# A change to a kernel

A Trainium2 kernel in Tile. Each change is traced through the code before it is run; then its result is given, and at the end why.

## The inputs

From the reference program:

~~~python
D_MODEL = 1024
BATCH = 1
SEQ = 256
DEPTH = 2
GRID_W = 64
CTX_LEN = 256
N_MIXERS = 3
EPS = 1e-6
ROPE_BASE = 10000.0
Q_BLOCK = 128
N_MOD = 6
MLA_HEADS = 8
MLA_NOPE = 128
MLA_ROPE = 64
MLA_V = 128
MLA_Q_RANK = 384
MLA_KV_RANK = 256
HG_HEADS = 8
HG_DK = D_MODEL // HG_HEADS
HG_DV = D_MODEL // HG_HEADS
HG_CHUNK = 64
DF_HEADS = 8
DF_DQK = D_MODEL // (2 * DF_HEADS)
DF_DV = 2 * DF_DQK
D_FF = -(-(8 * D_MODEL) // (3 * 256)) * 256
N_MLA = (DEPTH + N_MIXERS - 1) // N_MIXERS
N_HG = (DEPTH + N_MIXERS - 2) // N_MIXERS
N_DF = DEPTH // N_MIXERS
A_HEADS = 8
A_KV_HEADS = 2
A_GROUP = A_HEADS // A_KV_HEADS
A_HEAD_DIM = 64
A_WIDTH = A_HEADS * A_HEAD_DIM
A_KV_WIDTH = A_KV_HEADS * A_HEAD_DIM
A_SCALE = A_HEAD_DIM ** -0.5
ROPE_THETA = 10000.0
ROPE_FREQS = A_HEAD_DIM // 4
B_GROUPS = 4
B_WIDTH = D_MODEL // 2
B_GROUP_DIM = B_WIDTH // B_GROUPS
POOL_WINDOWS = (2, 4, 8, 16)
EVEN_IN = A_WIDTH + 2 * A_KV_WIDTH + B_WIDTH
EVEN_OUT = A_WIDTH + B_WIDTH
C_HEADS = 16
def setup_inputs(seed=0):
    out = dict(first_inputs(seed))
    for name, value in second_inputs(seed + 1).items():
        if name != "x":
            out[name + "_2"] = value
    return out
def setup_inputs(seed=0):
    import zlib
    import numpy as np
    out = dict(_drawn_inputs(seed))
    spreads = {}
    factors = {'norm1_w': 4.713,
     'norm2_w': 5.658,
     'mla_q_norm_w': 8.0,
     'mla_kv_norm_w': 8.0,
     'mla_qn_w': 8.0,
     'mla_qr_w': 8.0,
     'mla_kn_w': 8.0,
     'mla_kr_w': 8.0,
     'hg_o_norm_w': 25.567,
     'a_q_gain_2': 64.0,
     'a_k_gain_2': 63.711,
     'na_rel_bias_2': 27.593,
     'moe_b_group_2': 64.0,
     'moe_b_expert_2': 58.384,
     'ctx_2': 4.573,
     'c_ctx_2': 5.497,
     'ada_b_2': 8.0,
     'norm_mix_g_2': 6.349,
     'norm_ffn_g_2': 8.0,
     'pool_w_2': 4.028,
     'pool_scale_2': 8.0,
     'odd_w_in_2': 3.927,
     'odd_w_out_2': 3.906,
     'moe_w_group_2': 6.681,
     'moe_w_expert_2': 6.608,
     'moe_w1_2': 6.276,
     'moe_w3_2': 5.834,
     'moe_w2_2': 5.814}
    for name, (base, spread) in spreads.items():
        noise = np.random.default_rng([zlib.crc32(name.encode()), seed]).standard_normal(out[name].shape)
        drawn = base * np.exp(spread * noise) if base else spread * noise
        out[name] = jnp.asarray(drawn.astype(out[name].dtype))
    for name, factor in factors.items():
        out[name] = (out[name] * factor).astype(out[name].dtype)
    return out
~~~

## The kernel

This version passes the check below. Parts that the changes do not touch are left out, as marked.

~~~python
import math
from contextlib import ExitStack, contextmanager
import numpy as np
import concourse.bass as bass
import concourse.tile as tile
from concourse import mybir
F32 = mybir.dt.float32
F32R = mybir.dt.float32r
I32 = mybir.dt.int32
AF = mybir.ActivationFunctionType
ALU = mybir.AluOpType
AX = mybir.AxisListType
PSUM = bass.MemoryType.PSUM
P = 128
D = 1024
NC = 8
T = 512
S = 256
# ... lines 19 to 31 left out
        return np.ascontiguousarray(np.concatenate(self.parts, axis=1))
# ... lines 33 to 42 left out
def consts():
# ... lines 44 to 68 left out
    ang = np.concatenate([ar, ar, ac, ac], -1).T
    ang = np.concatenate([ang, ang], 0)
# ... lines 71 to 84 stand in the diff
    c.add("e32", np.tile(np.arange(32, dtype=f), (P, 1)))
    c.add("d32", np.tile(32 - np.arange(32, dtype=f), (P, 1)))
# ... lines 87 to 102 left out
def pack(w, mc):
    k, m = w.shape
    kc = k // P
    return np.ascontiguousarray(
        w.reshape(kc, P, m // (P * mc), mc * P).transpose(2, 1, 0, 3).reshape(m // (P * mc), P, kc * mc * P)
    )
# ... lines 109 to 141 left out
def layout(i):
# ... lines 143 to 151 left out
    a["x1"] = np.ascontiguousarray(np.concatenate([feat(i["ctx"][0]), feat(i["x"][0])], 2))
    a["ctx2"] = np.ascontiguousarray(feat(i["ctx_2"][0]))
# ... lines 154 to 160 stand in the diff
    a["mla_uk"] = pack(np.ascontiguousarray(w[:, :, :128]).reshape(256, 1024), 8)
    a["mla_uv"] = pack(np.ascontiguousarray(w[:, :, 128:]).reshape(256, 1024), 8)
    a["mla_o"] = pack(i["mla_w_o"][0], 2)
# ... lines 164 to 198 left out
class Net:
    def __init__(self, tc, I, out, cat, sat, ctx, stages=99, tap=None):
        self.tc, self.nc, self.I, self.out = tc, tc.nc, I, out
# ... lines 202 to 205 left out
        self.cpool = pool("cpool", 1)
        self.sm = pool("sm", 16)
# ... lines 208 to 214 stand in the diff
    def dense(self, name):
        tc = self.tc
        with tc.tile_pool(name=f"ck{name}", bufs=self.CK) as self.ck:
            with tc.tile_pool(name=f"w{name}", bufs=2) as self.wpool:
                yield
# ... lines 220 to 227 left out
    def c(self, name):
        o, n = self.cat[name]
        return self.cst[:, o : o + n]
    def s(self, name):
        o, n = self.sat[name]
        return self.sml[:, o : o + n]
    def chunk(self, dt=F32, shape=(P, 512), name="ck"):
        return self.ck.tile(list(shape), dt, tag="ck", name=name)
# ... lines 236 to 238 left out
    def ps(self, name="ps"):
        return self.psum.tile([P, 512], F32, tag="ps", name=name)
    def raw(self, key, pool=None):
        if key in self.ready:
# ... lines 243 to 251 left out
    def split_w(self, key):
        r = self.raw(key)
# ... lines 254 to 256 left out
        self.nc.scalar.copy(h, r)
        self.nc.vector.tensor_tensor(l, r, h.bitcast(F32), op=ALU.subtract)
        return h, l
    def tick(self, n=1):
        for _ in range(n):
# ... lines 262 to 270 stand in the diff
        self.nc.scalar.copy(h[:, :n], src)
        (eng or self.nc.vector).tensor_tensor(l[:, :n], src, h[:, :n].bitcast(F32), op=ALU.subtract)
        return h, l
    def mm3(self, out, w, a, start, stop):
        mm = self.nc.tensor.matmul
        mm(out, w[0], a[0], start=start, stop=False)
        mm(out, w[0], a[1], start=False, stop=False)
        mm(out, w[1], a[0], start=False, stop=stop)
    def linear(self, keys, kc, mc, acts, sl, consume, first=0):
        n = sl.stop - sl.start
        for u, key in enumerate(keys):
            h, l = self.split_w(key)
            hv = h.rearrange("p (k m) -> p k m", k=kc)
            lv = l.rearrange("p (k m) -> p k m", k=kc)
            for m in range(mc):
                ps = self.ps()
                ms = slice(m * P, (m + 1) * P)
                for k in range(kc):
                    self.mm3(
                        ps[:, :n],
                        (hv[:, k, ms], lv[:, k, ms]),
                        (acts[k][0][:, sl], acts[k][1][:, sl]),
                        k == 0,
# ... lines 294 to 301 stand in the diff
        r = self.chunk(name="r")[:rows, :n]
        q = self.chunk(name="q")[:rows, :n]
# ... lines 304 to 310 left out
    def full_rstd(self, chunks, n):
        nc = self.nc
        s1 = self.ps("s1")
        for k, x in enumerate(chunks):
            sq = self.chunk(name="sq")
            nc.scalar.activation(sq[:, :n], x, AF.Square)
            j = k % 4
            nc.tensor.matmul(s1[32 * j : 32 * j + 32, :n], self.c("ones")[:, :32], sq[:, :n], start=k < 4, stop=k >= 4)
        e = self.chunk(name="s1s")
        nc.scalar.copy(e[:, :n], s1[:, :n])
        nt = n // P
        s2 = self.ps("s2")
        for t in range(nt):
            nc.tensor.matmul(
# ... lines 325 to 330 stand in the diff
                s3[:, t * P : (t + 1) * P],
                y[:, t : t + 1].broadcast_to([P, P]),
                self.c("ident"),
                start=True,
                stop=True,
# ... lines 336 to 341 stand in the diff
        st = self.sm.tile([P, 3, 32], F32, tag="rq", name="rq", bufs=2)
        v, y, q = (st[:, i, :n] for i in range(3))
        V.tensor_scalar(v, src, ninv, EPS, op0=ALU.mult, op1=ALU.add)
# ... lines 345 to 353 left out
    def modulated(self, mod, normw, m_shift, m_scale, segs, sl, keep=False):
        nc = self.nc
        n = sl.stop - sl.start
        A = self.sm.tile([P, 16], F32, tag="modA", name="modA", bufs=2)
# ... lines 358 to 368 left out
        for k in range(NC):
# ... lines 370 to 381 left out
            out.append(t if keep else self.split(t[:, :n], n, eng))
        return out
    def gated_add(self, k, ps, mod, m, segs, sl):
        for cs, row in segs:
            x = self.X[:, k, sl.start + cs.start : sl.start + cs.stop]
            self.nc.vector.scalar_tensor_tensor(
                x, ps[:, cs], self.m(mod, m, row)[:, k : k + 1], x, op0=ALU.mult, op1=ALU.add
            )
# ... lines 390 to 395 stand in the diff
        nc.sync.dma_start(self.sml[:], I["smalls"])
        nc.sync.dma_start(self.cst[:], I["consts"])
        nc.sync.dma_start(self.X[:], I["x1"])
        self.selr = self.cpool.tile([P, 4, P], F32R, name="selr")
        nc.scalar.copy(self.selr[:], self.raw(("sel",)).rearrange("p (a b) -> p a b", a=4))
# ... lines 401 to 410 left out
    def ada(self, blk, l, bias, banks=range(3)):
        nc = self.nc
        name = "ada1" if blk == 0 else "ada2"
# ... lines 414 to 419 stand in the diff
                for j in range(4):
                    nc.tensor.matmul(
                        ps[32 * j : 32 * j + 32, :],
                        self.cs[:, blk, k, :],
# ... lines 424 to 430 left out
            nc.scalar.copy(e[:], ps[:])
            tp = self.ps("adat")
            for b in range(4):
                nc.tensor.transpose(tp[:, b * P : (b + 1) * P], e[:, b * P : (b + 1) * P], self.c("ident"))
            tv = tp[:].rearrange("p (b j r) -> p r j b", b=4, j=4)
            for row in range(2):
                nc.vector.tensor_tensor(
                    mod[:, row].rearrange("p (j b) -> p j b", j=4),
                    tv[:, row],
# ... lines 440 to 445 stand in the diff
        self.nc.scalar.activation(sq[:, :n], src, AF.Square)
        return sq[:, :n]
    def sum_row(self, ps, j, r, sq, start, stop, half=False, n=512):
        w = self.c("halfcol" if half else "onecol")[:, 31 - r : 63 - r]
        self.nc.tensor.matmul(ps[32 * j : 32 * j + 32, :n], w, sq, start=start, stop=stop)
    def spread(self, R, j, r, n=512):
        ps = self.ps("spread")
        w = self.selr[32 * j : 32 * j + 32, r, :]
        self.nc.tensor.matmul(ps[:, :n], w, R[0][32 * j : 32 * j + 32, :n], start=True, stop=False)
        self.nc.tensor.matmul(ps[:, :n], w, R[1][32 * j : 32 * j + 32, :n], start=False, stop=True)
        return ps
    def rows_rstd(self, ps, col, rows=P, n=512):
        r = self.rstd(ps[:rows, :n], self.c("ninv")[:rows, col : col + 1], rows, n)
        h = self.chunk(F32R, name="rh")
        l = self.chunk(F32R, name="rl")
        self.nc.scalar.copy(h[:rows, :n], r)
        self.nc.vector.tensor_tensor(l[:rows, :n], r, h[:rows, :n].bitcast(F32), op=ALU.subtract)
        return h, l
    def rope(self, t):
        nc = self.nc
        x = t[:, S:T]
        ps = self.ps("rot")
        nc.tensor.matmul(ps[:, :S], self.c("rot"), x, start=True, stop=True)
        y = self.chunk(name="ry")
        nc.vector.tensor_tensor(y[:, :S], ps[:, :S], self.c("sin"), op=ALU.mult)
        nc.vector.tensor_tensor(x, x, self.c("cos"), op=ALU.mult)
        nc.vector.tensor_tensor(x, x, y[:, :S], op=ALU.add)
    def softmax(self, ps, nk, scale):
        nc = self.nc
        st = self.small(4)
# ... lines 476 to 483 left out
    def turned(self, p, nk):
        nc = self.nc
        tp = self.ps("tp")
        for kc in range(nk // P):
            nc.tensor.transpose(tp[:, kc * P : (kc + 1) * P], p[:, kc * P : (kc + 1) * P], self.c("ident"))
# ... lines 489 to 491 left out
    def attend(self, units):
        held = []
        def finish(stage):
            for u in held:
                if u[0] == stage:
# ... lines 497 to 499 left out
                    else:
                        u[1][3](u[2])
                        held.remove(u)
                    return
        for i, u in enumerate(units):
            ps = u[0]()
            held.append([0, u, self.softmax(ps, u[1], u[2])])
            if i >= self.AHEAD:
# ... lines 508 to 513 stand in the diff
            finish(1)
# ... lines 515 to 580 stand in the diff
                        cur["o"] = self.ps("o")
                    o = cur["o"]
                    for kc in range(nk // P):
                        nc.tensor.matmul(
                            o[:, qc * P : (qc + 1) * P],
                            V[kc][h // 4][:, (h % 4) * P : (h % 4 + 1) * P],
                            pt[:, kc * P : (kc + 1) * P],
                            start=kc == 0,
                            stop=kc == nk // P - 1,
# ... lines 590 to 597 left out
    def token_major(self, key, kc, acts, nh, width, tcs=range(4)):
        h, l = self.split_w(key)
        hv = h.rearrange("p (k m) -> p k m", k=kc)
        lv = l.rearrange("p (k m) -> p k m", k=kc)
        per = 512 // width
        out, at = [], 0
        for t in tcs:
            ts = slice(t * P, (t + 1) * P)
            row = []
            for n in range(nh):
                ns = slice(n * width, (n + 1) * width)
                if at % per == 0:
                    ps, e = self.ps(), self.chunk(name="tm")
                o = slice(at % per * width, (at % per + 1) * width)
                for k in range(kc):
                    self.mm3(
                        ps[:, o],
                        (acts[k][0][:, ts], acts[k][1][:, ts]),
                        (hv[:, k, ns], lv[:, k, ns]),
                        k == 0,
                        k == kc - 1,
                    )
                row.append(e[:, o])
# ... lines 621 to 626 stand in the diff
        nc, I = self.nc, self.I
        n = sl.stop - sl.start
        for g, (h0, nh) in enumerate(HID):
            U, held = [], []
            def take(k, ps):
# ... lines 632 to 634 left out
                p1 = held.pop()
# ... lines 636 to 653 left out
    def lower_bounds(self, pool):
# ... lines 655 to 663 left out
        nc.vector.reciprocal(sm, sm)
# ... lines 665 to 670 stand in the diff
    def hgrn_(self, a, mod, hpool):
        nc, I = self.nc, self.I
        lb, om = self.lower_bounds(hpool)
        mk = hpool.tile([P, 8, P], mybir.dt.uint8, name="mk")
        nc.vector.tensor_copy(mk[:], self.raw(("masks",)).rearrange("p (a b) -> p a b", a=8))
        zero = hpool.tile([P, 1], F32, name="zero")
        nc.vector.memset(zero[:], 0.0)
        lat = slice(S, T)
        O, G = [], []
        sums = self.psum.tile([P, 512], F32, tag="ps", name="osum")
        for hp in range(4):
# ... lines 682 to 684 left out
            fc, kc, fl, kl = ([self.chunk(name=nm) for _ in range(2)] for nm in ("fc", "kc", "fl", "kl"))
# ... lines 686 to 690 left out
            def take_z(d):
                def take(k, ps):
                    i = d * 8 + hp * 2 + k
                    o_, l_ = om[:, i : i + 1], lb[:, i : i + 1]
                    ks = slice(k * S, (k + 1) * S)
                    ft, kt = self.chunk(name="f"), self.chunk(name="k")
                    nc.scalar.activation(ft[:], ps[:], AF.Sigmoid)
                    nc.scalar.activation(kt[:], ps[:], AF.Sigmoid, scale=-1.0)
                    nc.vector.tensor_scalar(fl[d][:, ks], ft[:, S:], o_, l_, op0=ALU.mult, op1=ALU.add)
                    nc.vector.tensor_scalar(kl[d][:, ks], kt[:, S:], o_, None, op0=ALU.mult)
                    nc.vector.tensor_scalar(fc[d][:, ks], ft[:, :S], o_, l_, op0=ALU.mult, op1=ALU.add)
                    nc.vector.tensor_scalar(kc[d][:, ks], kt[:, :S], o_, None, op0=ALU.mult)
                return take
            self.linear([("hg_in", base + 1)], 8, 2, a, slice(0, T), take_z(0))
            self.linear([("hg_in", base + 2)], 8, 2, a, slice(0, T), take_z(1))
            self.linear([("hg_in", base)], 8, 2, a, lat, take_q)
# ... lines 707 to 814 stand in the diff
            rb = self.spread(R, hp, 0)
            ot = O[hp]
            nc.vector.scalar_tensor_tensor(ot[:], ot[:], self.s("on"), rb[:], op0=ALU.mult, op1=ALU.mult)
            nc.gpsimd.tensor_tensor(ot[:], ot[:], G[hp][:], op=ALU.mult)
            h, lo = self.split(ot[:])
            for k in range(2):
                ks = slice(k * S, (k + 1) * S)
                A.append((h[:, ks], lo[:, ks]))
# ... lines 823 to 831 left out
    def even(self, a, mod, segs, sl):
        nc, I = self.nc, self.I
        cnt = [self.chunk(name="cnt") for _ in range(2)]
        for i in range(2):
            nc.sync.dma_start(cnt[i][:], I["cnts"][:, i * 512 : (i + 1) * 512])
        Q, K, U, V = [], [], [], []
        sums, tok = self.ps("sums"), self.ps("tok")
        def take(k, ps):
            t = self.chunk(name="eq")
            if k < 4:
# ... lines 842 to 872 stand in the diff
        A = [None] * 8
        pw = self.split_w(("pool_w", 0))
        for g, w in enumerate((2, 4, 8, 16)):
            m = self.chunk(name="mean")
            for q in range(2):
# ... lines 878 to 880 left out
                step, n = 1, 272
                while step < w:
                    n -= step
                    nc.gpsimd.tensor_tensor(nxt[:, :n], cur[:, :n], cur[:, step : step + n], op=ALU.add)
                    cur, nxt = nxt, cur
                    step *= 2
                c1 = cnt[g // 2][:, (g % 2) * S : (g % 2 + 1) * S]
# ... lines 888 to 900 stand in the diff
        units, cur = [], {}
        for c in range(4):
            for qc in range(4):
                for kv in range(2):
                    nk = S if qc < 2 else T
                    hs = slice(64 * kv, 64 * kv + 64)
                    def scores(c=c, hs=hs, qs=slice(qc * P, (qc + 1) * P), nk=nk):
                        ps = self.ps("sc")
                        nc.tensor.matmul(ps[:, :nk], Q[c][hs, qs], K[0][hs, :nk], start=True, stop=True)
                        return ps
                    def apply(pt, c=c, qc=qc, kv=kv, hs=hs, nk=nk):
# ... lines 912 to 914 left out
                        for kc in range(nk // P):
                            nc.tensor.matmul(
                                o[hs, qc * P : (qc + 1) * P],
                                V[0][:, kc * P + 64 * kv : kc * P + 64 * kv + 64],
                                pt[:, kc * P : (kc + 1) * P],
                                start=kc == 0,
                                stop=kc == nk // P - 1,
                            )
                        if qc == 3 and kv == 1:
                            A[c] = self.split(o[:])
                    units.append((scores, nk, scale[:, qc * 8 + c * 2 + kv : qc * 8 + c * 2 + kv + 1], apply))
        self.attend(units)
        self.linear(
            [("ev_out", u) for u in range(4)], 8, 2, A, sl, lambda k, ps: self.gated_add(k, ps, mod, 2, segs, sl)
        )
    def odd(self, a, mod):
        nc, I = self.nc, self.I
        lat = slice(S, T)
        Q, K, V = [], [], []
        def take_q(k, ps):
            if k % 2 == 0:
                Q.append(self.chunk(name="oq"))
            nc.scalar.mul(Q[-1][:, (k % 2) * S : (k % 2 + 1) * S], ps[:, :S], 0.125)
# ... lines 938 to 945 left out
        A = []
        units, cur = [], {}
        for c in range(8):
            for qc in range(2):
                for hh in range(2):
                    hs = slice(64 * hh, 64 * hh + 64)
                    def scores(c=c, qc=qc, hh=hh, hs=hs):
                        if qc == 0:
                            b = cur[c, hh] = self.chunk(name="bias")
                            nc.sync.dma_start(b[:], I["bias"][c, :, hh * 512 : (hh + 1) * 512])
                        ps = self.ps("sc")
                        qs = slice((c % 2) * S + qc * P, (c % 2) * S + (qc + 1) * P)
                        nc.tensor.matmul(ps[:], Q[c // 2][hs, qs], K[c][hs, :], start=True, stop=True)
                        nc.vector.tensor_tensor(
                            ps[:, S:T], ps[:, S:T], cur[c, hh][:, qc * S : (qc + 1) * S], op=ALU.add
                        )
                        return ps
# ... lines 963 to 995 left out
    def moe(self, l, kept, mod, segs, sl, after):
        nc, I, tc = self.nc, self.I, self.tc
        n = sl.stop - sl.start
        TC = n // P
        G = 2 if n == T else 4
# ... lines 1001 to 1005 left out
        ps = self.ps("lg")
# ... lines 1007 to 1010 left out
        tp = self.ps("lgt")
        for t in range(TC):
            nc.tensor.transpose(tp[:, t * 36 : (t + 1) * 36], lg[:36, t * P : (t + 1) * P], self.c("ident")[:36, :36])
# ... lines 1014 to 1020 left out
        V, ACT = nc.vector, nc.scalar
        bc = lambda t, m: t.unsqueeze(2).broadcast_to([P, TC, m])
# ... lines 1023 to 1065 left out
            nc.tensor.matmul(pp[:, 256:288], self.c("ones"), both[:, u], start=u == 0, stop=u == TC - 1)
# ... lines 1067 to 1092 left out
                    nc.tensor.transpose(tp[:, c * P : (c + 1) * P], kept[k][:, t * P : (t + 1) * P], self.c("ident"))
# ... lines 1094 to 1138 left out
                k = self.sm.tile([P, 8], F32, tag="ks", name="ks", bufs=4)
# ... lines 1140 to 1190 left out
                nc.tensor.transpose(tp[:, c * P : (c + 1) * P], u[:, c * P : (c + 1) * P], self.c("ident"))
# ... lines 1192 to 1236 left out
        kt, kr = keys(0.0)
        nxt = [0]
        total = self.RING + self.ring2.bufs
        first = len([k for k in order if k in self.ready])
        def static(g):
            def get(nm, x, half):
                i = nxt[0]
                key = (f"moe_{nm}", l, g * G + x, half)
# ... lines 1245 to 1266 left out
        with tc.For_i(0, r, 1):
            kt, kr = keys(lo_t[:])
# ... lines 1269 to 1283 left out
    def run(self):
        nc, tc, I = self.nc, self.tc, self.I
# ... lines 1286 to 1289 left out
        with self.dense("a"):
# ... lines 1291 to 1295 left out
            self.background += [
# ... lines 1297 to 1301 left out
            self.pace = 1
            self.mla(a, m0, whole, al)
# ... lines 1304 to 1318 stand in the diff
                return
            a = self.modulated(m1, "norm2_1", 3, 4, latent, lat)
            self.ffn(1, a, m1, latent, lat)
# ... lines 1322 to 1332 stand in the diff
            self.moe(0, h, n0, whole, al, [("od_in", 4 + u) for u in range(4)] + [("od_in", u) for u in range(2)])
            self.tap("x_moe0", self.X[:])
        if self.stages < 7:
            return
        with self.dense("b"):
            a = self.modulated(n1, "nmix_1", 0, 1, whole, al)
            self.odd(a, n1)
            self.tap("x_odd", self.X[:])
# ... lines 1341 to 1354 left out
def kernel(**inputs):
# ... lines 1356 to 1359 left out
    I = {
# ... lines 1361 to 1369 left out
~~~

## The check

Each version is built for the chip and then run in the instruction-level simulator with its race detector on. The run must end, and the outputs must be finite and agree with the reference within bounds. A version can fail by a data race, a semaphore race, a deadlock, NaN or inf, wrong values, a read of memory that it has not written, or a refusal by the build. The simulator fills memory that was never written with NaN and refuses most reads of bytes that still belong to an earlier tile. Tile gives a tile its slot at its first write; tiles of one tag take their slots in the order in which the code first writes them, while other ready work may be reordered; a deadlock over slots is found when the kernel is built.

## Change 1, to the kernel above

~~~diff
--- before.py
+++ after.py
@@ -71,14 +71,14 @@
     c.add("cos", np.cos(ang).astype(f))
     c.add("sin", np.sin(ang).astype(f))
     c.add("tri", np.triu(np.ones((P, P), f), 1))
-    n = np.ones((P, 4), f)
-    n[:, 0] = 1.0
-    n[0:32, 0], n[32:64, 0], n[64:96, 0] = 1 / 384, 1 / 256, 1 / 128
-    n[:, 1] = 1 / 128
+    n = np.ones((P, 5), f)
+    n[:, 0] = 1 / 256
+    n[:32, 1], n[32:, 1] = 1 / 384, 1 / 128
+    n[:, 2] = 1 / 128
     for j in range(4):
-        n[32 * j + 2 : 32 * j + 4, 1] = 1 / 64
-    n[:, 2] = 1 / 64
+        n[32 * j + 2 : 32 * j + 4, 2] = 1 / 64
     n[:, 3] = 1 / 128
+    n[:, 4] = 1 / 64
     c.add("ninv", n)
     c.add("iota", np.tile(np.arange(256, dtype=f), (P, 1)))
     c.add("slot", (np.arange(16)[None] * P + np.arange(P)[:, None]).astype(f))
@@ -154,7 +154,7 @@
     a["ada1"] = np.ascontiguousarray(i["ada_w"])
     a["ada2"] = np.ascontiguousarray(i["ada_w_2"])
     w = i["mla_w_in"][0]
-    a["mla_in"] = pack(np.concatenate([w, w[:, 640:704]], 1), 2)
+    a["mla_in"] = pack(np.concatenate([w[:, 384:704], w[:, 640:704], w[:, :384]], 1), 2)
     w = i["mla_w_uq"][0].reshape(384, 8, 192)
     a["mla_uq"] = pack(np.concatenate([w[:, :, :128].reshape(384, 1024), w[:, :, 128:].reshape(384, 512)], 1), 4)
     w = i["mla_w_ukv"][0].reshape(256, 8, 256)
@@ -208,7 +208,7 @@
         self.ring = pool("ring", self.RING)
         self.psum = pool("psum", 8, space=PSUM)
         self.ring2 = None
-        self.ready, self.background = {}, []
+        self.ready, self.background, self.side, self.due = {}, [], [], []
         self.load_consts()
     RING = 6
     @contextmanager
@@ -262,9 +262,26 @@
             if self.background:
                 if next(self.background[0], self) is self:
                     self.background.pop(0)
-    def drain(self, name=None):
-        while self.background:
+    def need(self, key, bank):
+        while len(self.mods[key]) <= bank or self.half_done[key]:
             self.tick()
+    def later(self, n, fn):
+        self.due.append([n, fn])
+    def step(self):
+        for d in self.due:
+            d[0] -= 1
+        while self.due and self.due[0][0] <= 0:
+            self.due.pop(0)[1]()
+        if self.side and next(self.side[0], self) is self:
+            self.side.pop(0)
+    def flush(self):
+        while self.due:
+            self.due.pop(0)[1]()
+    def finish_side(self, ticks=0):
+        while self.side:
+            if next(self.side[0], self) is self:
+                self.side.pop(0)
+            self.tick(ticks)
     def split(self, src, n=512, eng=None):
         h = self.chunk(F32R, name="h")
         l = self.chunk(F32R, name="l")
@@ -294,8 +311,9 @@
                         k == kc - 1,
                     )
                 consume(first + u * mc + m, ps)
+                self.step()
             self.tick(self.pace)
-    pace = 0
+    pace = fill = 0
     def rstd(self, src, ninv, rows=P, n=512):
         nc = self.nc
         v = self.chunk(name="v")[:rows, :n]
@@ -325,6 +343,7 @@
                 s2[:, t : t + 1], e[:, t * P : (t + 1) * P], self.c("ones4")[:, 0:1], start=True, stop=True
             )
         y = self.rsqrt(s2[:, :nt], 1.0 / D, nt)
+        self.tick(self.fill)
         s3 = self.ps("s3")
         for t in range(nt):
             nc.tensor.matmul(
@@ -336,6 +355,7 @@
             )
         r = self.chunk(name="rs")
         nc.scalar.copy(r[:, :n], s3[:, :n])
+        self.tick(self.fill)
         return r[:, :n]
     def rsqrt(self, src, ninv, n):
         V = self.nc.vector
@@ -390,6 +410,7 @@
     def load_consts(self):
         nc, I = self.nc, self.I
         self.mods = {(b, l): [] for b in range(2) for l in range(2)}
+        self.half_done = {k: False for k in self.mods}
         self.cst = self.cpool.tile(list(I["consts"].shape), F32, name="cst")
         self.sml = self.cpool.tile(list(I["smalls"].shape), F32, name="sml")
         self.X = self.cpool.tile([P, NC, T], F32, name="X")
@@ -414,6 +435,7 @@
         for n in banks:
             mod = self.cpool.tile([P, 2, 16], F32, name=f"mod{blk}{l}{n}")
             self.mods[blk, l].append(mod)
+            self.half_done[blk, l] = True
             ps = self.ps("ada")
             for k in range(NC):
                 r = self.raw((name, l, slice(k * P, (k + 1) * P), slice(n * 2048, (n + 1) * 2048)))
@@ -440,6 +462,7 @@
                     self.s(bias)[:, n * 16 : (n + 1) * 16].rearrange("p (j b) -> p j b", j=4),
                     op=ALU.add,
                 )
+            self.half_done[blk, l] = False
             yield
     def square(self, src, n=512):
         sq = self.chunk(name="sq")
@@ -508,6 +531,7 @@
                 finish(0)
             if i >= self.AHEAD + 1:
                 finish(1)
+            self.step()
             self.tick(self.pace)
         while held:
             finish(0)
@@ -515,66 +539,88 @@
     AHEAD = 3
     def mla(self, a, mod, segs, sl):
         nc, I = self.nc, self.I
-        raws, sums = [], self.ps("sums")
-        place = [(0, True, False), (0, False, False), (0, False, True), (1, True, False), (1, False, True), (2, True, True)]
+        scaled = lambda t, w, rb: nc.vector.scalar_tensor_tensor(t[:], t[:], w, rb[:], op0=ALU.mult, op1=ALU.mult)
+        raws, ckv, cq = {}, [], []
+        s_kv, s_q = self.ps("skv"), self.ps("sq")
         def take(k, ps):
-            t = self.chunk(name="cq")
+            t = raws[k] = self.chunk(name="cq")
             nc.scalar.copy(t[:], ps[:])
-            raws.append(t)
-            j, st, sp = place[k]
-            self.sum_row(sums, j, 0, self.square(ps[:]), st, sp)
+            sq = self.square(ps[:])
+            if k < 2:
+                self.later(1, lambda: self.sum_row(s_kv, 0, 0, sq, k == 0, k == 1))
+            elif k == 2:
+                self.later(1, lambda: self.sum_row(s_q, 1, 0, sq, True, True))
+            else:
+                self.later(1, lambda: self.sum_row(s_q, 0, 0, sq, k == 3, k == 5))
+            if k == 2:
+                R = self.rows_rstd(s_kv, 0, 32)
+                def go():
+                    rb = self.spread(R, 0, 0)
+                    for i in range(2):
+                        scaled(raws[i], self.s("cq")[:, 3 + i : 4 + i], rb)
+                        ckv.append(self.split(raws[i][:]))
+                self.later(2, go)
         self.linear([("mla_in", u) for u in range(3)], 8, 2, a, sl, take)
-        R = self.rows_rstd(sums, 0, 96)
-        cn = []
-        for j, ks in ((0, (0, 1, 2)), (1, (3, 4)), (2, (5,))):
-            rb = self.spread(R, j, 0)
-            for k in ks:
-                w = self.s("cq")[:, k : k + 1] if k < 5 else self.s("kr")
-                nc.vector.scalar_tensor_tensor(raws[k][:], raws[k][:], w, rb[:], op0=ALU.mult, op1=ALU.mult)
-                if k < 5:
-                    cn.append(self.split(raws[k][:]))
-        KR = raws[5]
-        self.rope(KR)
-        KN, sums = [], self.ps("sums")
+        self.flush()
+        RQ = self.rows_rstd(s_q, 1, 64)
+        def cq_go():
+            rb = self.spread(RQ, 0, 0)
+            for i in range(3):
+                scaled(raws[3 + i], self.s("cq")[:, i : i + 1], rb)
+                cq.append(self.split(raws[3 + i][:]))
+        def kr_go():
+            scaled(raws[2], self.s("kr"), self.spread(RQ, 1, 0))
+            self.rope(raws[2])
+        self.later(4, cq_go)
+        self.later(7, kr_go)
+        KR = raws[2]
+        KN, s_k = [], self.ps("sk")
         def take(k, ps):
             t = self.chunk(name="kn")
             nc.scalar.copy(t[:], ps[:])
             KN.append(t)
-            self.sum_row(sums, k % 4, k // 4, self.square(ps[:]), k < 4, k >= 4)
-        self.linear([("mla_uk", 0)], 2, 8, cn[3:], sl, take)
-        RK = self.rows_rstd(sums, 3)
-        Q, sums = [], self.ps("sums")
+            sq = self.square(ps[:])
+            self.later(1, lambda: self.sum_row(s_k, k % 4, k // 4, sq, k < 4, k >= 4))
+        self.linear([("mla_uk", 0)], 2, 8, ckv, sl, take)
+        self.flush()
+        RK = self.rows_rstd(s_k, 3)
+        Q, s_q2 = [], self.ps("sq2")
         def take(k, ps):
             t = self.chunk(name="q")
             nc.scalar.copy(t[:], ps[:])
             Q.append(t)
             sq = self.square(ps[:])
             if k < 8:
-                self.sum_row(sums, k % 4, k // 4, sq, k < 4, False)
+                self.later(1, lambda: self.sum_row(s_q2, k % 4, k // 4, sq, k < 4, False))
             else:
-                self.sum_row(sums, k - 8, 2, sq, False, True, half=True)
-        self.linear([("mla_uq", u) for u in range(3)], 3, 4, cn[:3], sl, take)
-        for k in range(8):
-            rb = self.spread(RK, k % 4, k // 4)
-            nc.vector.scalar_tensor_tensor(KN[k][:], KN[k][:], self.s("kn"), rb[:], op0=ALU.mult, op1=ALU.mult)
-        R = self.rows_rstd(sums, 1)
-        V = self.token_major(("mla_uv", 0), 2, cn[3:], 2, 512)
-        for k in range(12):
-            rb = self.spread(R, k % 4, k // 4) if k < 8 else self.spread(R, k - 8, 3)
-            w = self.s("qn") if k < 8 else self.s("qr")
-            nc.vector.scalar_tensor_tensor(Q[k][:], Q[k][:], w, rb[:], op0=ALU.mult, op1=ALU.mult)
-            if k >= 8:
+                self.later(1, lambda: self.sum_row(s_q2, k - 8, 2, sq, False, True, half=True))
+        self.linear([("mla_uq", u) for u in range(3)], 3, 4, cq, sl, take)
+        self.flush()
+        RN = self.rows_rstd(s_q2, 2)
+        V = self.token_major(("mla_uv", 0), 2, ckv, 2, 512)
+        def prepare(h):
+            if h > 7:
+                return
+            scaled(KN[h], self.s("kn"), self.spread(RK, h % 4, h // 4))
+            scaled(Q[h], self.s("qn"), self.spread(RN, h % 4, h // 4))
+            if h % 2 == 0:
+                k = 8 + h // 2
+                scaled(Q[k], self.s("qr"), self.spread(RN, h // 2, 3))
                 self.rope(Q[k])
+        prepare(0)
+        prepare(1)
         scale = 1.0 / math.sqrt(192)
         O, units, cur = [], [], {}
         for h in range(8):
             for qc in range(4):
                 nk = S if qc < 2 else T
-                def scores(h=h, qs=slice(qc * P, (qc + 1) * P), nk=nk):
+                def scores(h=h, qc=qc, qs=slice(qc * P, (qc + 1) * P), nk=nk):
                     hs = slice(64 * (h % 2), 64 * (h % 2) + 64)
                     ps = self.ps("sc")
                     nc.tensor.matmul(ps[:, :nk], Q[h][:, qs], KN[h][:, :nk], start=True, stop=False)
                     nc.tensor.matmul(ps[:, :nk], Q[8 + h // 2][hs, qs], KR[hs, :nk], start=False, stop=True)
+                    if qc == 0:
+                        prepare(h + 2)
                     return ps
                 def apply(pt, h=h, qc=qc, nk=nk):
                     if qc == 0:
@@ -621,6 +667,7 @@
                 at += 1
                 if at % per == 0:
                     self.nc.scalar.copy(e[:], ps[:])
+                    self.step()
             out.append(row)
         return out
     def ffn(self, l, a, mod, segs, sl):
@@ -665,6 +712,115 @@
         nc.vector.tensor_tensor(lb, e1, sm, op=ALU.mult)
         nc.vector.tensor_scalar(om, lb, -1.0, 1.0, op0=ALU.mult, op1=ALU.add)
         return lb, om
+    def hg_chain(self, hp, q, fc, kc, fl, kl, V, O, sums, mk, zero):
+        nc = self.nc
+        zr = zero[:].broadcast_to([P, S - 1])
+        decs = []
+        for k in range(2):
+            ks = slice(k * S, (k + 1) * S)
+            kf, ff, kb, fb = kc[0][:, ks], fc[0][:, ks], kc[1][:, ks], fc[1][:, ks]
+            dec = self.chunk(name="dec")
+            nc.vector.tensor_tensor_scan(dec[:, S - 2 :: -1], ff[:, S - 1 : 0 : -1], zr, 1.0, op0=ALU.mult, op1=ALU.add)
+            nc.vector.tensor_tensor_scan(dec[:, S + 1 : T], fb[:, 0 : S - 1], zr, 1.0, op0=ALU.mult, op1=ALU.add)
+            nc.gpsimd.tensor_tensor(dec[:, 0 : S - 1], dec[:, 0 : S - 1], kf[:, 0 : S - 1], op=ALU.mult)
+            nc.gpsimd.tensor_copy(dec[:, S - 1 : S], kf[:, S - 1 : S])
+            nc.gpsimd.tensor_tensor(dec[:, S + 1 : T], dec[:, S + 1 : T], kb[:, 1:S], op=ALU.mult)
+            nc.gpsimd.tensor_copy(dec[:, S : S + 1], kb[:, 0:1])
+            decs.append(dec)
+        Tf, Tb = fl
+        Kf, Kb = kl
+        Qf, Qb = self.chunk(name="Qf"), self.chunk(name="Qb")
+        qt, kt = q, self.chunk(name="kt")
+        nc.vector.tensor_tensor(kt[:], Kf[:], Kb[:], op=ALU.add)
+        nc.vector.tensor_tensor(Qf[:], q[:], Tf[:], op=ALU.mult)
+        nc.vector.tensor_tensor(Qb[:], q[:], Tb[:], op=ALU.mult)
+        yield
+        att, far = self.chunk(name="att"), self.chunk(name="far")
+        mul = lambda e, o, i: e.tensor_tensor(o, o, i, op=ALU.mult)
+        for lev in range(9):
+            nqt, nkt = qt, kt
+            if lev < 8:
+                h = 1 << lev
+                blk = lambda t: t[:].rearrange("p (b s h) -> p b s h", s=2, h=h)
+                nqt, nkt = self.chunk(name="qt"), self.chunk(name="kt")
+                nc.scalar.copy(blk(nqt)[:, :, 1], blk(Qf)[:, :, 1])
+                nc.scalar.copy(blk(nqt)[:, :, 0], blk(Qb)[:, :, 0])
+                nc.scalar.copy(blk(nkt)[:, :, 0], blk(Kf)[:, :, 0])
+                nc.scalar.copy(blk(nkt)[:, :, 1], blk(Kb)[:, :, 1])
+                nb = T // (2 * h)
+                tv = lambda t: t[:, : 2 * nb].rearrange("p (b s) -> p b s", s=2)
+                bc = lambda t, side: tv(t)[:, :, side : side + 1].broadcast_to([P, nb, h])
+                mul(nc.vector, blk(Qf)[:, :, 1], bc(Tf, 0))
+                mul(nc.vector, blk(Qb)[:, :, 0], bc(Tb, 1))
+                if lev < 7:
+                    mul(nc.gpsimd, blk(Kf)[:, :, 0], bc(Tf, 1))
+                    mul(nc.vector, blk(Kb)[:, :, 1], bc(Tb, 0))
+                    nf, nb_ = self.chunk(name="Tf"), self.chunk(name="Tb")
+                    nc.vector.tensor_tensor(nf[:, :nb], tv(Tf)[:, :, 0], tv(Tf)[:, :, 1], op=ALU.mult)
+                    nc.vector.tensor_tensor(nb_[:, :nb], tv(Tb)[:, :, 0], tv(Tb)[:, :, 1], op=ALU.mult)
+                    Tf, Tb = nf, nb_
+            ps = self.ps("att")
+            for k in range(2):
+                for t in range(2):
+                    s_ = 1 - t if lev == 8 else t
+                    nc.tensor.matmul(
+                        ps[:, (2 * k + t) * P : (2 * k + t + 1) * P],
+                        kt[:, k * S + s_ * P : k * S + (s_ + 1) * P],
+                        qt[:, k * S + t * P : k * S + (t + 1) * P],
+                        start=True,
+                        stop=True,
+                    )
+            if lev == 0:
+                nc.vector.tensor_copy(att[:], ps[:])
+            elif lev < 8:
+                nc.vector.copy_predicated(
+                    att[:].rearrange("p (a b) -> p a b", a=4),
+                    mk[:, lev, :].unsqueeze(1).broadcast_to([P, 4, P]),
+                    ps[:].rearrange("p (a b) -> p a b", a=4),
+                )
+            else:
+                nc.scalar.copy(far[:], ps[:])
+            qt, kt = nqt, nkt
+            if lev == 0:
+                ktok = []
+                for dec in decs:
+                    tp = self.ps("ktp")
+                    for j in range(4):
+                        nc.tensor.transpose(tp[:, j * P : (j + 1) * P], dec[:, j * P : (j + 1) * P], self.c("ident"))
+                    x = self.chunk(name="ktok")
+                    nc.scalar.copy(x[:], tp[:])
+                    ktok.append(x)
+            elif lev == 1:
+                sp = self.ps("st")
+                for k in range(2):
+                    for d in range(2):
+                        for t in range(2):
+                            nc.tensor.matmul(
+                                sp[:, (2 * k + d) * P : (2 * k + d + 1) * P],
+                                ktok[k][:, (2 * d + t) * P : (2 * d + t + 1) * P],
+                                V[t][0][:, k * P : (k + 1) * P],
+                                start=t == 0,
+                                stop=t == 1,
+                            )
+                states = self.chunk(name="states")
+                nc.scalar.copy(states[:], sp[:])
+            yield
+        o = self.ps("ho")
+        for k in range(2):
+            es = slice(k * P, (k + 1) * P)
+            for t in range(2):
+                os_ = slice((2 * k + t) * P, (2 * k + t + 1) * P)
+                mm = nc.tensor.matmul
+                mm(o[:, os_], V[2 + t][0][:, es], att[:, os_], start=True, stop=False)
+                mm(o[:, os_], states[:, 2 * k * P : (2 * k + 1) * P], Qf[:, os_], start=False, stop=False)
+                mm(o[:, os_], states[:, (2 * k + 1) * P : (2 * k + 2) * P], Qb[:, os_], start=False, stop=False)
+                mm(o[:, os_], V[3 - t][0][:, es], far[:, os_], start=False, stop=True)
+        ot = self.chunk(name="ot")
+        nc.scalar.copy(ot[:], o[:])
+        O.append(ot)
+        sq = self.square(o[:])
+        yield
+        self.sum_row(sums, hp, 0, sq, True, True)
     def hgrn(self, a, mod):
         with self.tc.tile_pool(name="hgp", bufs=1) as hp:
             self.hgrn_(a, mod, hp)
@@ -707,108 +863,9 @@
             V = self.token_major(("hg_in", base + 3), 8, a, 1, 256)
             self.linear([("hg_in", base + 4)], 8, 2, a, lat, take_g)
             G.append(g)
-            states = []
-            for k in range(2):
-                ks = slice(k * S, (k + 1) * S)
-                kf, ff, kb, fb = kc[0][:, ks], fc[0][:, ks], kc[1][:, ks], fc[1][:, ks]
-                dec = self.chunk(name="dec")
-                nc.vector.tensor_tensor_scan(
-                    dec[:, S - 2 :: -1], ff[:, S - 1 : 0 : -1], zero[:].broadcast_to([P, S - 1]), 1.0, op0=ALU.mult, op1=ALU.add
-                )
-                nc.vector.tensor_tensor_scan(
-                    dec[:, S + 1 : T], fb[:, 0 : S - 1], zero[:].broadcast_to([P, S - 1]), 1.0, op0=ALU.mult, op1=ALU.add
-                )
-                nc.gpsimd.tensor_tensor(dec[:, 0 : S - 1], dec[:, 0 : S - 1], kf[:, 0 : S - 1], op=ALU.mult)
-                nc.gpsimd.tensor_copy(dec[:, S - 1 : S], kf[:, S - 1 : S])
-                nc.gpsimd.tensor_tensor(dec[:, S + 1 : T], dec[:, S + 1 : T], kb[:, 1:S], op=ALU.mult)
-                nc.gpsimd.tensor_copy(dec[:, S : S + 1], kb[:, 0:1])
-                tp = self.ps("ktp")
-                for j in range(4):
-                    nc.tensor.transpose(tp[:, j * P : (j + 1) * P], dec[:, j * P : (j + 1) * P], self.c("ident"))
-                kt = self.chunk(name="ktok")
-                nc.scalar.copy(kt[:], tp[:])
-                sp = self.ps("st")
-                for d in range(2):
-                    for t in range(2):
-                        nc.tensor.matmul(
-                            sp[:, d * P : (d + 1) * P],
-                            kt[:, (2 * d + t) * P : (2 * d + t + 1) * P],
-                            V[t][0][:, k * P : (k + 1) * P],
-                            start=t == 0,
-                            stop=t == 1,
-                        )
-                st = self.chunk(name="state")
-                nc.scalar.copy(st[:, :S], sp[:, :S])
-                states.append(st)
-            v3 = lambda t: t[:].rearrange("p (k t) -> p k t", k=2)
-            Tf, Tb = fl
-            Kf, Kb = kl
-            Qf, Qb = self.chunk(name="Qf"), self.chunk(name="Qb")
-            qt, kt = q, self.chunk(name="kt")
-            nc.gpsimd.tensor_tensor(kt[:], Kf[:], Kb[:], op=ALU.add)
-            nc.vector.tensor_tensor(Qf[:], q[:], Tf[:], op=ALU.mult)
-            nc.vector.tensor_tensor(Qb[:], q[:], Tb[:], op=ALU.mult)
-            att = self.chunk(name="att")
-            far = self.chunk(name="far")
-            for lev in range(9):
-                if lev:
-                    h = 1 << (lev - 1)
-                    qt, kt = self.chunk(name="qt"), self.chunk(name="kt")
-                    blk = lambda t: t[:].rearrange("p (b s h) -> p b s h", s=2, h=h)
-                    nc.scalar.copy(blk(qt)[:, :, 1], blk(Qf)[:, :, 1])
-                    nc.scalar.copy(blk(qt)[:, :, 0], blk(Qb)[:, :, 0])
-                    nc.scalar.copy(blk(kt)[:, :, 0], blk(Kf)[:, :, 0])
-                    nc.scalar.copy(blk(kt)[:, :, 1], blk(Kb)[:, :, 1])
-                ps = self.ps("att")
-                for k in range(2):
-                    for t in range(2):
-                        s_ = 1 - t if lev == 8 else t
-                        nc.tensor.matmul(
-                            ps[:, (2 * k + t) * P : (2 * k + t + 1) * P],
-                            kt[:, k * S + s_ * P : k * S + (s_ + 1) * P],
-                            qt[:, k * S + t * P : k * S + (t + 1) * P],
-                            start=True,
-                            stop=True,
-                        )
-                if lev == 0:
-                    nc.vector.tensor_copy(att[:], ps[:])
-                elif lev < 8:
-                    nc.vector.copy_predicated(
-                        att[:].rearrange("p (a b) -> p a b", a=4),
-                        mk[:, lev, :].unsqueeze(1).broadcast_to([P, 4, P]),
-                        ps[:].rearrange("p (a b) -> p a b", a=4),
-                    )
-                else:
-                    nc.scalar.copy(far[:], ps[:])
-                if lev:
-                    nb = T // (2 * h)
-                    tv = lambda t: t[:, : 2 * nb].rearrange("p (b s) -> p b s", s=2)
-                    bc = lambda t, side: tv(t)[:, :, side : side + 1].broadcast_to([P, nb, h])
-                    mul = lambda e, o, i: e.tensor_tensor(o, o, i, op=ALU.mult)
-                    mul(nc.vector, blk(Qf)[:, :, 1], bc(Tf, 0))
-                    mul(nc.vector, blk(Qb)[:, :, 0], bc(Tb, 1))
-                    if lev < 8:
-                        mul(nc.gpsimd, blk(Kf)[:, :, 0], bc(Tf, 1))
-                        mul(nc.gpsimd, blk(Kb)[:, :, 1], bc(Tb, 0))
-                        nf, nb_ = self.chunk(name="Tf"), self.chunk(name="Tb")
-                        nc.vector.tensor_tensor(nf[:, :nb], tv(Tf)[:, :, 0], tv(Tf)[:, :, 1], op=ALU.mult)
-                        nc.vector.tensor_tensor(nb_[:, :nb], tv(Tb)[:, :, 0], tv(Tb)[:, :, 1], op=ALU.mult)
-                        Tf, Tb = nf, nb_
-            o = self.ps("ho")
-            for k in range(2):
-                es = slice(k * P, (k + 1) * P)
-                for t in range(2):
-                    os_ = slice((2 * k + t) * P, (2 * k + t + 1) * P)
-                    mm = nc.tensor.matmul
-                    mm(o[:, os_], V[2 + t][0][:, es], att[:, os_], start=True, stop=False)
-                    mm(o[:, os_], V[3 - t][0][:, es], far[:, os_], start=False, stop=False)
-                    mm(o[:, os_], states[k][:, 0:P], Qf[:, os_], start=False, stop=False)
-                    mm(o[:, os_], states[k][:, P:S], Qb[:, os_], start=False, stop=True)
-            ot = self.chunk(name="ot")
-            nc.scalar.copy(ot[:], o[:])
-            O.append(ot)
-            sq = self.square(o[:])
-            self.sum_row(sums, hp, 0, sq, True, True)
+            self.finish_side()
+            self.side.append(self.hg_chain(hp, q, fc, kc, fl, kl, V, O, sums, mk, zero))
+        self.finish_side(1)
         R = self.rows_rstd(sums, 3)
         A = []
         for hp in range(4):
@@ -842,31 +899,40 @@
                 nc.scalar.activation(t[:], ps[:], AF.Copy, scale=self.s("aq"))
                 Q.append(t)
                 sq = self.square(ps[:])
-                for c in range(4):
-                    nc.tensor.matmul(
-                        tok[:, c * 8 + k * 2 : c * 8 + k * 2 + 2],
-                        sq[:, c * P : (c + 1) * P],
-                        self.c("halfcol")[:, 31:33],
-                        start=True,
-                        stop=True,
-                    )
-                self.rope(t)
+                def go():
+                    for c in range(4):
+                        nc.tensor.matmul(
+                            tok[:, c * 8 + k * 2 : c * 8 + k * 2 + 2],
+                            sq[:, c * P : (c + 1) * P],
+                            self.c("halfcol")[:, 31:33],
+                            start=True,
+                            stop=True,
+                        )
+                    self.rope(t)
+                self.later(1, go)
                 return
             nc.scalar.copy(t[:], ps[:])
             if k == 4:
-                self.sum_row(sums, 0, 0, self.square(ps[:]), True, True, half=True)
-                R = self.rows_rstd(sums, 2, 32)
-                rb = self.spread(R, 0, 2)
-                nc.vector.scalar_tensor_tensor(t[:], t[:], self.s("ak"), rb[:], op0=ALU.mult, op1=ALU.mult)
-                self.rope(t)
+                sq = self.square(ps[:])
                 K.append(t)
+                def norm():
+                    self.sum_row(sums, 0, 0, sq, True, True, half=True)
+                    R = self.rows_rstd(sums, 4, 32)
+                    def go():
+                        rb = self.spread(R, 0, 2)
+                        nc.vector.scalar_tensor_tensor(t[:], t[:], self.s("ak"), rb[:], op0=ALU.mult, op1=ALU.mult)
+                    self.later(2, go)
+                    self.later(3, lambda: self.rope(t))
+                self.later(1, norm)
             elif k == 5:
-                tp = self.ps("vt")
-                for c in range(4):
-                    nc.tensor.transpose(tp[:, c * P : (c + 1) * P], t[:, c * P : (c + 1) * P], self.c("ident"))
-                v = self.chunk(name="ev")
-                nc.scalar.copy(v[:], tp[:])
-                V.append(v)
+                def turn():
+                    tp = self.ps("vt")
+                    for c in range(4):
+                        nc.tensor.transpose(tp[:, c * P : (c + 1) * P], t[:, c * P : (c + 1) * P], self.c("ident"))
+                    v = self.chunk(name="ev")
+                    nc.scalar.copy(v[:], tp[:])
+                    V.append(v)
+                self.later(1, turn)
             else:
                 U.append(t)
         self.linear([("ev_in", u) for u in (2, 3, 4)], 8, 2, a, sl, take, first=4)
@@ -888,13 +954,17 @@
                 nc.vector.tensor_tensor(m[:, q * S : (q + 1) * S], cur[:, 8 - w // 2 : 8 - w // 2 + S], c1, op=ALU.mult)
             nc.vector.tensor_tensor(m[:], m[:], U[g][:], op=ALU.subtract)
             mh = self.split(m[:])
-            ps = self.ps("mix")
-            gs = slice(g * P, (g + 1) * P)
-            self.mm3(ps[:], (pw[0][:, gs], pw[1][:, gs]), (mh[0][:], mh[1][:]), True, True)
-            b = self.chunk(name="b")
-            nc.vector.tensor_scalar(b[:], ps[:], self.s("psc")[:, g : g + 1], None, op0=ALU.mult)
-            A[4 + g] = self.split(b[:])
+            def mix(g=g, mh=mh):
+                ps = self.ps("mix")
+                gs = slice(g * P, (g + 1) * P)
+                self.mm3(ps[:], (pw[0][:, gs], pw[1][:, gs]), (mh[0][:], mh[1][:]), True, True)
+                b = self.chunk(name="b")
+                nc.vector.tensor_scalar(b[:], ps[:], self.s("psc")[:, g : g + 1], None, op0=ALU.mult)
+                A[4 + g] = self.split(b[:])
+            self.later(10 + 4 * g, mix)
         self.linear([("ev_in", u) for u in (0, 1)], 8, 2, a, sl, take)
+        while not self.due[0][1].__name__ == "mix":
+            self.due.pop(0)[1]()
         rq = self.rsqrt(tok[:, :32], 1.0 / 64, 32)
         scale = self.small(32)
         nc.vector.tensor_scalar(scale, rq, 0.125, None, op0=ALU.mult)
@@ -1304,15 +1374,16 @@
             self.tap("x_mla", self.X[:])
             if self.stages < 2:
                 return
-            self.pace = 2
+            self.fill = 2
             a = self.modulated(m0, "norm2_0", 3, 4, whole, al)
             self.ffn(0, a, m0, whole, al)
             self.tap("x_ffn0", self.X[:])
             if self.stages < 3:
                 return
-            self.drain()
+            self.pace = 0
+            self.need((0, 1), 2)
             a = self.modulated(m1, "norm1_1", 0, 1, whole, al)
-            nc.sync.dma_start(self.X[:, :, 0:S], I["ctx2"])
+            nc.gpsimd.dma_start(self.X[:, :, 0:S], I["ctx2"])
             self.hgrn(a, m1)
             self.tap("x_hg", self.X[:])
             if self.stages < 4:
@@ -1322,11 +1393,14 @@
             self.tap("x_ffn1", self.X[:])
             if self.stages < 5:
                 return
+            self.need((1, 0), 2)
             a = self.modulated(n0, "nmix_0", 0, 1, whole, al)
             self.even(a, n0, whole, al)
             self.tap("x_even", self.X[:])
             if self.stages < 6:
                 return
+            self.need((1, 1), 2)
+            self.fill = 0
             self.fetch(self.expert_keys(0, 2)[: self.RING])
         with self.experts("0", 44, 3):
             h = self.modulated(n0, "nffn_0", 3, 4, whole, al, keep=True)
~~~

### Trace

1. Hunks in diff order, no judgement.
- `consts`: `ninv` grows from 4 to 5 columns, reordered.
- `layout`: `mla_in` columns become ckv, kr, kr, cq.
- `__init__`: adds `self.side` and `self.due` lists.
- `drain` is replaced by `need`, `later`, `step`, `flush`, `finish_side`.
- `linear`: `self.step()` after each `consume`; class attribute `fill = 0`.
- `full_rstd`: two `self.tick(self.fill)` calls.
- `load_consts` and `ada`: `half_done` flags.
- `attend`: `self.step()` per unit.
- `mla`: deferred sums, two PSUM tiles `s_kv` and `s_q`, `prepare(h)`.
- `token_major`: `self.step()` per copied chunk.
- `hgrn_`: loop body moves to the generator `hg_chain`, driven by `step` and `finish_side`.
- `even`: Q-side sums and ropes, K norm, V transpose and pool mixing deferred; a pop loop before `rsqrt(tok...)`.
- `run`: pace and fill, `need` calls, the ctx2 load moved to `nc.gpsimd`.

2. `ninv`. Column 0 is 1/256 and is read by `rows_rstd(s_kv, 0, 32)`. Column 1 is 1/384 for rows 0-31 and 1/128 below, read by `rows_rstd(s_q, 1, 64)`: cq in quadrant 0, the doubled kr (2 x 64 columns) in quadrant 1. Column 2 is the old column 1, read for `s_q2`; column 3 stays 1/128 for `s_k` and the hgrn sums; column 4 is the old column 2, read by `rows_rstd(sums, 4, 32)`. The printed callers match.

3. `mla_in`. 320 + 64 + 384 = 768 columns, the same width as before. Chunks k=0,1 are ckv, 2 is kr twice, 3-5 are cq. Weights follow: `self.s("cq")[:, 3 + i : 4 + i]` for ckv, `i : i + 1` for cq, `self.s("kr")` for chunk 2. This closes.

4. The queue itself. `later` does `self.due.append([n, fn])`. `step` decrements every entry, then runs `while self.due and self.due[0][0] <= 0: self.due.pop(0)[1]()`. Only the head is tested, so the list is strictly first-in first-out, with no sort. An entry with a large count holds back every entry behind it. Each user has to be run with that in mind.

5. `mla_in` by hand. k=0: [1,sum] falls to 0 in the step after `consume` and runs. k=1 likewise, so `s_kv` is complete before `take(2)` calls `rows_rstd(s_kv, 0, 32)`. k=2: [1,sum],[2,go] becomes 0,1; the sum runs. k=3: [1,go],[1,sum] becomes 0,0; both run, and `ckv` gets its two pairs. k=4 and 5 run at once. `s_q` then has quadrant 1 from k=2 and quadrant 0 from k=3..5. The Trainium skill's PSUM page says a first matmul clears bits per bank and quadrant, so the two groups do not disturb each other.

6. `mla_uk` by hand. The queue starts [4,cq_go],[7,kr_go]; the sums of k=0..2 wait behind. Step 4 runs `cq_go`; step 7 runs `kr_go` and then sums 0..6; step 8 runs sum 7. The order k=0..7 is kept, so starts (k<4) precede stops (k>=4). `self.flush()` precedes `rows_rstd(s_k, 3)`. `cq` holds three pairs before `mla_uq`. `take(k, ps)` is a new scope per call, so late binding of `k` and `sq` is not a fault.

7. `prepare`. `prepare(0)` and `prepare(1)` run first; scores of h, qc 0 emit `prepare(h + 2)`. Q[8] is roped in `prepare(0)`, Q[9] at h=0, Q[11] at h=4. Units h+2 are emitted later, so KN and Q are scaled before they are read, and `h > 7` returns. This closes.

8. `hg_chain`. At lev 0 the scores use `q` and Kf+Kb; the block selections for h=1 are copied before Qf, Qb, Kf, Kb are multiplied, and lev 1 reads those copies as `qt, kt`. At lev 7, h=128, the K and T updates are skipped, as in the removed code at its lev 8. At lev 8, `h` is not renewed and `qt, kt` are the pair made at lev 7. `states` holds 4 blocks, indexed (2k+d). Each `finish_side` empties the previous chain, and `finish_side(1)` the last, before `rows_rstd(sums, 3)`. Extra chunks stay live across the next pair's linears; the value of `CK` is left out, so the chunk total cannot be formed.

9. `even`, first linear, k=4..9. k=4: `norm` runs in its step and appends [2,go],[3,rope]. k=5: the queue is [1,go],[2,rope],[0,turn]; nothing runs. k=6: go reaches 0 and runs. k=7: rope reaches 0 and runs, then turn. The queue is empty and K, V, U are built before the pool loop. This closes.

10. `even`, pool loop. For g=0..3 `self.later(10 + 4 * g, mix)` leaves [10,mix],[14,mix],[18,mix],[22,mix]. Then `self.linear([("ev_in", u) for u in (0, 1)], ...)` makes 2 x 2 = 4 calls of `take`, k=0..3, each with `self.later(1, go)`. Question: do these four run?
- k=0: append [1,go0]; step gives [9,13,17,21,0]. The head is 9, so nothing pops.
- k=1: head 8. k=2: head 7. k=3: head 6.
- End: [6,mix],[10,mix],[14,mix],[18,mix],[-3,go0],[-2,go1],[-1,go2],[0,go3].

11. Next line: `while not self.due[0][1].__name__ == "mix":` pops until the head is a mix. The head already is one, since the nested function is named `mix`. The loop makes zero trips. It would pop the `go` entries only if they stood in front, but they were appended behind.

12. What follows is `rq = self.rsqrt(tok[:, :32], 1.0 / 64, 32)`, whose first instruction is `V.tensor_scalar(v, src, ninv, EPS, ...)` with `src` the tok slice. The only printed writes to `tok` are the matmuls in `go`, none of which has been emitted. `tok` comes from `self.ps("tok")`, which gets its slot only at a first write. So the VectorE read is of a tile with no writer before it. No dependency can repair this: in program order the read comes first, and the writes are emitted later, during the steps of `attend`.

13. The same omission reaches Q: `self.rope(t)` sits in `go`, so the first `scores` read un-roped latent columns, a wrong-value fault that comes later. In `attend` the head mix needs six more steps, and mix 3 eighteen, before `go0` can run.

14. Remaining places. `need` loops on `len(self.mods[key]) <= bank or half_done`; for (0,1) with bank 2 it ticks until three banks are finished. The background list is left out, so no more is said. The ctx2 load on `nc.gpsimd` is an ordinary DRAM-to-SBUF DMA, ordered by Tile after earlier accesses to `X`.

15. Weighing. The `mla` and `hg_chain` reorderings close as far as printed, apart from the untotalled chunk space. The `even` queue fault is certain on every schedule, because it lies in the order of emission. The first thing met is a read of the PSUM tile `tok` before any write: never-written memory. The builder might object to such a read itself, and the wrong ropes would come second. The forecast is a failure by an unwritten read.

Verdict before the run: it reads memory that it has not written, or goes out of bounds (chance of passing: 3 in 100).

### Result

The version read memory that it had not written, or went out of bounds.

~~~text
RuntimeError: Attempt to read data for psum tensor tok_9880 (id: 428) accessed memory that's potentially conflicting with
  - ps_10190 (line 240, 
~~~

## Trying a fix

Steps 10 to 12 found it: tok_9880 is the `tok` that `rsqrt` reads before any `go` writes it; ps_10190, line 240, is a `self.ps` tile; the message is cut there. Sorting in `later` cures every use. Mixes outlasting two `split_w` calls likely risk `pw`'s slot; it moves too.

~~~diff
--- before.py
+++ after.py
@@ -268,4 +268,5 @@
     def later(self, n, fn):
         self.due.append([n, fn])
+        self.due.sort(key=lambda d: d[0])
     def step(self):
         for d in self.due:
@@ -938,5 +939,4 @@
         self.linear([("ev_in", u) for u in (2, 3, 4)], 8, 2, a, sl, take, first=4)
         A = [None] * 8
-        pw = self.split_w(("pool_w", 0))
         for g, w in enumerate((2, 4, 8, 16)):
             m = self.chunk(name="mean")
@@ -964,4 +964,5 @@
             self.later(10 + 4 * g, mix)
         self.linear([("ev_in", u) for u in (0, 1)], 8, 2, a, sl, take)
+        pw = self.split_w(("pool_w", 0))
         while not self.due[0][1].__name__ == "mix":
             self.due.pop(0)[1]()
~~~

Each `go` now runs in its own step, filling all 32 `tok` columns and roping Q before `rsqrt`. Mixes keep counts 6, 10, 14, 18, within 32 attention units. Stable sorting keeps the sum order in `mla`. `pw` is bound before any mix and no longer spans the two `ev_in` splits. The left-out `raw`, `split_w` and `CK` could still hide a slot deadlock, and the long `hg_chain` has not been checked by values; passing is more likely than not. Chance of passing: 69 in 100.

The patched version passed the check.

The run confirms that the ordered queue ends the unwritten read; the patched version was not run on a chip. It cures the fault: by the code the sort alone puts each `go` before the read, and the deferral of the mixes is kept. The `pw` move was a guess at the left-out `split_w`, and no run tested it alone. It gives up the early emission of that split, ahead of the pool loop.

## Why change 1 failed

The stated rule decides the case: a tile gets its slot at its first write, and a read emitted ahead of every writer has no dependency that could repair it. Before the change `take` emitted the `tok` matmuls inline, so all four chunks were written before `rsqrt`. The fault would be met on a chip too: the norms would be taken from other contents of PSUM.

The trace in hindsight. The forecast was right, by the right cause. Steps 10 to 12 decided it; their counts recount correctly.

Step 13 is false in "the first `scores` read un-roped latent columns". The first units have qc=0 and read Q columns 0 to 127, while `rope` alters `t[:, S:T]`; the first reader of those is the fifth unit, c=0, qc=2. The fault itself stands: 18 steps pass before `go0`, so c=0 and c=1 use un-roped Q. The patched version runs each `go` earlier and lacks it.

Step 15's "never-written memory" is inexact: the message names a conflict with another PSUM tile.

The chunk total in step 8 and the background list in step 14 rested on left-out lines; the pass of the patched version shows that neither breaks the check there.

To carry over. When a change defers work through a list whose runner tests only the head, put the real counts in by hand where long delays are queued before short ones. However the work is deferred, check that every read is emitted after the deferred writes whose bytes it needs.
